# A change to a kernel

A Trainium2 kernel in raw Bass. Each change is traced through the code before it is run; then its result is given, and at the end why.

## The inputs

From the reference program:

~~~python
D_MODEL = 1024
BATCH = 1
SEQ = 128
DEPTH = 2
DEC_BATCH = 1
DEC_SEQ = 512
PAST_LEN = 128
GRID_W = 64
HEAD_DIM = 64
N_HEADS = 8
N_KV_HEADS = 2
GROUP = N_HEADS // N_KV_HEADS
ATTN_W = N_HEADS * HEAD_DIM
KV_W = N_KV_HEADS * HEAD_DIM
WINDOW = 128
BLOCK = 128
HY_W = 512
FILT_EMB = 33
FILT_BANDS = (FILT_EMB - 1) // 2
FILT_HIDDEN = 64
D_FF = 2816
CONV_W = 3
ROPE_BASE = 10000.0
LN_EPS = 1e-5
DEEPNORM_ALPHA = (2 * DEPTH) ** 0.25
DEEPNORM_BETA = (8 * DEPTH) ** -0.25
IN_COLS = ATTN_W + 2 * KV_W + 3 * HY_W + 2 * D_MODEL
SPLITS = [ATTN_W, ATTN_W + KV_W, ATTN_W + 2 * KV_W, ATTN_W + 2 * KV_W + 3 * HY_W,
          ATTN_W + 2 * KV_W + 3 * HY_W + D_MODEL]
kernel_name = 'hybrid_dit_swa_hyena_deepnorm_step'
~~~

The reference program's inputs, by name, type and shape:

~~~text
x_prompt: float32 [1, 128, 1024]
x_sample: float32 [1, 512, 1024]
cache_k: float32 [1, 2, 128, 2, 64]
cache_v: float32 [1, 2, 128, 2, 64]
c: float32 [1, 1024]
c_ctx: float32 [1024]
w_ada: float32 [2, 1024, 6144]
b_ada: float32 [2, 6144]
w_in: float32 [2, 1024, 4352]
attn_sink: float32 [2, 8]
hy_conv_w: float32 [2, 3, 1536]
hy_conv_b: float32 [2, 1536]
filt_w1: float32 [2, 33, 64]
filt_b1: float32 [2, 64]
filt_freq1: float32 [2, 64]
filt_w2: float32 [2, 64, 64]
filt_b2: float32 [2, 64]
filt_freq2: float32 [2, 64]
filt_w3: float32 [2, 64, 1024]
hy_bias: float32 [2, 512]
w_pa: float32 [2, 512, 1024]
w_pb: float32 [2, 512, 1024]
w_out: float32 [2, 1024, 1024]
ln1_g: float32 [2, 1024]
ln1_b: float32 [2, 1024]
w_up: float32 [2, 1024, 5632]
ffn_conv_w: float32 [2, 3, 2816]
ffn_conv_b: float32 [2, 2816]
w_down: float32 [2, 2816, 1024]
ln2_g: float32 [2, 1024]
ln2_b: float32 [2, 1024]
~~~

## The kernel

This version passes the check below. Parts that the changes do not touch are left out, as marked.

~~~python
import math
from contextlib import ExitStack
import numpy as np
import concourse.bass as bass
from concourse import mybir
F32 = mybir.dt.float32
F32R = mybir.dt.float32r
BF16 = mybir.dt.bfloat16
ACT = mybir.ActivationFunctionType
ALU = mybir.AluOpType
P = 128
D_MODEL, DEPTH = 1024, 2
SEQ, DEC_SEQ, PAST = 128, 512, 128
HD, NH, NKV = 64, 8, 2
HY_W, D_FF = 512, 2816
ALPHA = (2 * DEPTH) ** 0.25
LN_EPS = 1e-5
KD = D_MODEL // P
NB = (SEQ + DEC_SEQ) // P
ROW = SEQ + DEC_SEQ + 4
HALF = ROW // 2
C0, L0 = 1, SEQ + 3
CTX, LAT = slice(C0, C0 + SEQ), slice(L0, L0 + DEC_SEQ)
NFF = D_FF // P
# ... lines 25 to 30 stand in the diff
DOWN_W = FH * P
F0_BLOCKS, F1_BLOCKS = 14, 16
GEMM = ([("q", 0), ("q", 1), ("k", 0), ("v", 0)] + [("z", i) for i in range(6)]
        + [("F", 1), ("F", 0), ("I", 0), ("F", 1), ("I", 1)]
        + [x for m in range(KD) for x in (("gate", m), ("proj", m))]
# ... lines 36 to 42 left out
def width(g):
# ... lines 44 to 46 left out
    return CHUNK if kind == "I" else WIDTH[kind]
def stream():
    order = [(0, "ada", s) for s in range(ADA_FIRST)]
    for layer in range(DEPTH):
        for g in range(NG):
            order.append((layer, "g", g))
            if layer == 0:
# ... lines 54 to 75 left out
NT = 2 * (SEQ + DEC_SEQ)
PAIRS = 5
SH1, SC1, G1, SH2, SC2, G2 = (8 * _i for _i in range(6))
KEYS = [[("own", 0, 1)], [("lat", 0, 2), ("ctx", 0, 1)], [("ctx", 0, 1), ("lat", 0, 3)],
        [("ctx", 0, 1), ("lat", 1, 3)], [("ctx", 0, 1), ("lat", 2, 2)]]
# ... lines 81 to 87 stand in the diff
    qkv_mm=10, qkv_out=10, rot_mm=5, rot_out=5, vt_mm=2, vt_out=4,
    z_mm=12, z_raw=12, z_acc=12, z_out=12, xu_ready=4,
    qk_mm=40, qk_out=40, soft_m=5, exp_out=40,
    pt_mm=40, pt_act=20, pt_dve=20, pv_mm=40, osb_out=5, ot_mm=5, at_hi=5, at_lo=5,
    filt_mm=10, filt_out=10, gs_src=10, gs_hi=10, gs_ready=10, gsp_mm=10, gsp_out=10,
# ... lines 93 to 100 left out
CREDIT = dict(w_split=2, down_mm=2, m_ready=1)
# ... lines 102 to 118 left out
class Counts:
    def __init__(self, order):
        self.order = order
        self.layer, self.n = 0, {}
    def start(self, layer):
        self.layer = layer
    def raised(self, event):
        self.n[event] = self.n.get(event, 0) + 1
        return 1
    def slot_of(self, g):
        return (self.layer * NG + g) % 2
    def due(self, event, n):
        return self.layer * EVENTS[event] + CREDIT.get(event, 0) + n
    def prev(self, event, n):
        return (self.layer - 1) * EVENTS[event] + CREDIT.get(event, 0) + n
    def now(self, event):
        return CREDIT.get(event, 0) + self.n[event]
    def end(self):
        for e, n in self.n.items():
            assert e == self.order or n == DEPTH * EVENTS[e], (e, n, EVENTS[e])
# ... lines 139 to 145 stand in the diff
        sem[n] = st.enter_context(nc.semaphore(n))
# ... lines 147 to 153 stand in the diff
    ident = sb("ident", [P, P])
    rot = sb("rot", [P, P])
    ones = sb("ones", [P, P])
    mask = sb("mask", [P, 5 * P], BF16)
    h2T = sb("h2T", [P, NT])
# ... lines 159 to 161 left out
    crow = sb("cond_by_row", [P, 2, D_MODEL])
    with ExitStack() as s:
        trig = sb("trig", [P, 2, DEC_SEQ], F32, s)
    with ExitStack() as s:
        prod = sb("prod", [P, 2, HY_W], F32, s)
    with ExitStack() as s:
        hsrc = sb("h_src_rows", [P, 2, ROW], F32, s)
    with ExitStack() as s:
# ... lines 170 to 172 left out
    with ExitStack() as s:
        rows0 = sb("mod_rows_first", [P, 4 * ADA_GROUP, P], F32, s)
        xin = sb("x_in", [P, NB, D_MODEL], F32, s)
# ... lines 176 to 180 left out
    with ExitStack() as s:
        yout = sb("y_rows", [P, NB, D_MODEL], F32, s)
    with ExitStack() as s:
        vhi = sb("v_hi", [P, 10, HY_W], F32R, s)
        vlo = sb("v_lo", [P, 10, HY_W], F32R, s)
    hhi = sb("h_hi", [P, KD, ROW], F32R)
    hlo = sb("h_lo", [P, KD, ROW], F32R)
    with ExitStack() as s:
        with ExitStack() as s2:
            q = sb("q", [P, 4, ROW], F32, s2)
        ath = sb("attn_hi", [P, 4, ROW], F32R, s)
# ... lines 192 to 197 stand in the diff
        with ExitStack() as s2:
            us = sb("u_spec", [P, 2, HY_W], F32, s2)
            uctx = sb("u_context", [P, HY_W], F32, s2)
        sb("k_v_space", [P, KV_SPACE], F32, s)
        atl = sb("attn_lo", [P, 4, ROW], F32R, s)
        with ExitStack() as s2:
            mlpv = sb("mlp_vec", [P, 4], F32, s2)
            turns2 = sb("sine_turns", [P, HY_W], F32, s2)
        x0c = sb("x0c", [P, NHY, ROW], F32, s)
        xu = sb("xu", [P, NHY, ROW], F32, s)
        with ExitStack() as s2:
# ... lines 209 to 216 stand in the diff
        with ExitStack() as s2:
            hyh = sb("hy_hi", [P, NHY, ROW], F32R, s2)
            hyl = sb("hy_lo", [P, NHY, ROW], F32R, s2)
        with ExitStack() as s2:
            gsp = sb("g_spec", [P, PAIRS, 2, HY_W], F32, s2)
            with ExitStack() as s3:
                filt = sb("filter_blocks", [P, 6, HY_W], F32, s3)
            with ExitStack() as s3:
                ureg = sb("u_blocks", [P, 4, HY_W], F32, s3)
                ufold = sb("u_fold", [P, 4, HY_W], F32, s3)
            yhi = sb("y_hi", [P, 2, 2, HY_W], F32R, s2)
            ylo = sb("y_lo", [P, 2, 2, HY_W], F32R, s2)
    with ExitStack() as s:
        sb("attn_space", [P, 4 * ROW], F32, s)
        with ExitStack() as s2:
            mlb = sb("merged_lo_end", [P, 2, ROW], F32R, s2)
        sb("k_v_space2", [P, KV_SPACE], F32, s)
        with ExitStack() as s2:
            m2_mid = sb("mean_squares", [P, ROW], F32, s2)
# ... lines 236 to 239 left out
    with ExitStack() as s:
        sums = sb("sums", [P, 2, ROW], F32, s)
        sq = sb("squares", [P, 2, ROW], F32, s)
        acth = sb("act_hi", [P, FH, ROW], F32R, s)
# ... lines 244 to 251 stand in the diff
        return mla[:, d, :] if d < KD - 2 else mlb[:, d - KD + 2, :]
    gp = st.enter_context(nc.psum_tensor("gemm_psum", [P, 4, 512], F32))
    ax = st.enter_context(nc.psum_tensor("aux_psum", [P, 4, 512], F32))
    def y_banks(b):
# ... lines 256 to 299 left out
    STREAM = stream()
    STEP = {item: n for n, item in enumerate(STREAM)}
# ... lines 302 to 312 left out
    def _(sp):
        lane = Counts(None)
        due = lane.due
        sp.dma_start(cs[:, :, :], A["cond"]).then_inc(sem["cond_in"], 16)
        for n, (L, what, i) in enumerate(STREAM):
            lane.start(L)
            if n == 2:
                sp.dma_start(ident[:, :], A["ident"]).then_inc(sem["x_in"], 16)
                sp.dma_start(xin[:, 0, :], A["x_prompt"][0]).then_inc(sem["x_in"], 16)
                sp.dma_start(xin[:, 1:NB, :], A["x_sample"][0].rearrange("(b p) d -> p b d", p=P))\
                    .then_inc(sem["x_in"], 16)
# ... lines 324 to 331 stand in the diff
                    sp.wait_ge(sem["ada_t"], 4 * (ADA_LATER.index((before[0], before[2])) + 1))
                else:
                    sp.wait_ge(sem["w_split"], NG * before[0] + CREDIT["w_split"] + before[2] + 1)
            if what == "ada":
                src, w = A["ada"][i] if L == 0 and i < ADA_FIRST else A["ada_t"][L, i], CHUNK
            elif GEMM[i][0] in "FI":
# ... lines 338 to 344 stand in the diff
            dst = A["y_prompt"][0] if b == 0 else A["y_sample"][0, P * (b - 1):P * b, :]
            sp.dma_start(dst, yout[:, b, :]).then_inc(sem["y_dma"], 16)
        sp.wait_ge(sem["y_dma"], 16 * NB)
    @block.tensor
    def _(pe):
# ... lines 350 to 359 stand in the diff
        for t in range(4):
            if t >= 2:
                pe.wait_ge(sem["row_first"], t - 1)
            ada(t)
        pe.wait_ge(sem["x_in"], 16 * 3)
# ... lines 365 to 373 left out
        for n, (a, b) in enumerate(cols):
# ... lines 375 to 377 left out
            for t in range(4 + 2 * n, 6 + 2 * n):
                pe.wait_ge(sem["row_first"], t - 1)
                ada(t)
        for t in range(10, 4 * ADA_GROUP):
            pe.wait_ge(sem["row_first"], t - 1)
            ada(t)
        for t in range(4 * ADA_GROUP):
            pe.wait_ge(sem["row_first"], t + 1)
            tr(ax[:, 3, 2 * t:2 * t + 2], rows0[0:2, t, :], ident[0:2, 0:2]).then_inc(sem["col_mm"], 1)
# ... lines 387 to 389 left out
        lane = Counts(None)
        due, raised, now, slot_of = lane.due, lane.raised, lane.now, lane.slot_of
        def tile(g, c, blocks, off, moving, event, ready=None):
# ... lines 393 to 397 left out
            for kk in range(blocks):
                if ready:
                    ready(kk)
                for n, (w, lo) in enumerate(((whi[s], False), (whi[s], True), (wlo[s], False))):
# ... lines 402 to 407 left out
        def tile_half(g, c, blocks, off, moving, event, hf, ready=None):
            t, s = TILES.index((g, c)), slot_of(g)
            for kk in range(blocks):
                if ready:
                    ready(kk)
                for n, (w, lo) in enumerate(((whi[s], False), (whi[s], True), (wlo[s], False))):
# ... lines 414 to 417 left out
        def tile_both(g, c, blocks, off, moving, event, ready=None):
# ... lines 419 to 423 left out
            for kk in range(blocks):
                if ready:
                    ready(kk)
                for n, (w, lo) in enumerate(((whi[s], False), (whi[s], True), (wlo[s], False))):
# ... lines 428 to 433 left out
        def opening(g0, event, banks, free, base, between):
            for hf in range(2):
                for p_ in range(2):
                    g = g0 + p_
                    s = slot_of(g)
                    if hf == 0:
                        pe.wait_ge(sem["w_split"], due("w_split", g + 1))
                    free(hf, p_)
                    for kk in range(KD):
                        if p_ == 0:
                            pe.wait_ge(sem["h_ready"], due("h_ready", base + KD * hf + kk + 1))
                        for c in range(2):
                            for n, (w, lo) in enumerate(((whi[s], False), (whi[s], True), (wlo[s], False))):
# ... lines 447 to 453 left out
        def both(g, moving, event, ready, each=False):
# ... lines 455 to 457 left out
            for kk in range(KD):
                ready(kk)
                for c in range(2):
                    for n, (w, lo) in enumerate(((whi[s], False), (whi[s], True), (wlo[s], False))):
# ... lines 462 to 469 left out
        def h_gemm(g, tiles, event, fresh=False):
            pe.wait_ge(sem["w_split"], due("w_split", g + 1))
# ... lines 472 to 476 left out
        def qk(b, n0, n1):
            for n in range(n0, n1):
# ... lines 479 to 486 left out
                for kd, f, m in KEYS[b]:
                    rhs = {"own": lambda: k[pr, 0, CTX], "ctx": lambda: kcT[pr, :],
# ... lines 489 to 523 left out
        def spectrum(pair_, places, bank, event):
            s = slot_of(gF + 1) if pair_ < 3 else slot_of(gF if event == "gsp_mm" else gF + 3)
            nk = len(places)
            for o in range(2):
# ... lines 528 to 530 left out
                for kb, pl in enumerate(places):
                    blk = (4 * pair_ + 2 * o + kb) if pair_ < 3 else (8 * (pair_ - 3) + 4 * o + kb)
                    cols_ = slice(P * blk, P * (blk + 1))
                    for n, (w, v) in enumerate(((whi, vhi), (whi, vlo), (wlo, vhi))):
# ... lines 535 to 537 left out
        def inverse(pair_, slot, first, final):
            ys = Y_SLOT[pair_]
            pe.wait_ge(sem["y_ready"], due("y_ready", 2 * pair_ + 2))
            for j in range(NHY):
                for o in range(2):
                    at = 512 * (2 * ((pair_ - 1) % 2) + o)
                    for n, (y, w) in enumerate(((yhi, whi), (yhi, wlo), (ylo, whi))):
# ... lines 545 to 559 left out
        for L in range(DEPTH):
            lane.start(L)
            def q_free(hf, p_):
                if hf:
                    pe.wait_ge(sem["qkv_out"], due("qkv_out", 2 * p_ + 2))
                elif L:
                    for m in (KD - 2, KD - 1):
                        pe.wait_ge(sem["down_out"], lane.prev("down_out", down_i(1, m, p_)))
            def q_between(kk):
                if L and kk == 3:
                    ln_stats(1, 1, lane.prev)
# ... lines 571 to 574 left out
            for r in range(5):
# ... lines 576 to 579 left out
                src = q[:, r, LAT] if r < 4 else k[:, 0, LAT]
                mm(ax[:, r % 4, :], rot[:, :], src, start=True, stop=True).then_inc(sem["rot_mm"], raised("rot_mm"))
# ... lines 582 to 590 left out
            pe.wait_ge(sem["vt_out"], due("vt_out", 4))
# ... lines 592 to 609 left out
            for n in range(10):
# ... lines 611 to 613 left out
                mm(ax[:, n % 4, :], h2T[:, at:at + P], w3[:, HY_W * (n % 2):HY_W * (n % 2 + 1)],
                           start=True, stop=True).then_inc(sem["filt_mm"], raised("filt_mm"))
            pe.wait_ge(sem["filt_out"], due("filt_out", 10))
            pe.wait_ge(sem["w_split"], due("w_split", gF + 1))
            pe.wait_ge(sem["gs_ready"], due("gs_ready", 6))
            for p_ in GSP_PAIRS:
# ... lines 620 to 622 left out
                if p_ == 0:
                    pe.wait_ge(sem["w_split"], due("w_split", gF + 2))
# ... lines 625 to 634 left out
            for j in range(NHY):
                for o in range(2):
                    cols_ = slice(P * (12 + o), P * (13 + o))
                    for n, (y, w) in enumerate(((yhi, whi), (yhi, wlo), (ylo, whi))):
# ... lines 639 to 642 left out
            pe.wait_ge(sem["w_split"], due("w_split", gF + 3))
            inverse(1, slot_of(gF + 2), True, False)
            pe.wait_ge(sem["w_split"], due("w_split", gF + 4))
# ... lines 646 to 648 left out
            pe.wait_ge(sem["w_split"], due("w_split", gF + 5))
            inverse(3, slot_of(gF + 4), False, False)
            inverse(4, slot_of(gF + 4), False, True)
            for m in range(KD):
# ... lines 653 to 656 left out
                pe.wait_ge(sem["w_split"], due("w_split", g + 2))
# ... lines 658 to 663 left out
            for i in range(2):
                g = at_g("out", i)
                pe.wait_ge(sem["w_split"], due("w_split", g + 1))
# ... lines 667 to 670 left out
            for hf in range(2):
                for m in range(4, KD):
                    g = at_g("out", m // 2)
                    if hf == 0:
                        pe.wait_ge(sem["w_split"], due("w_split", g + 1))
# ... lines 676 to 689 left out
            for hf in range(2):
# ... lines 691 to 698 left out
                for m in range(KD - 2 if hf else KD):
                    g = at_g("down", KD * hf + m)
                    pe.wait_ge(sem["w_split"], due("w_split", g + 1))
                    tile_both(g, 0, FH, 0, a_mov, "down_mm", a_in if m == 0 else None)
            for hf in range(2):
                for m in range(KD - 2, KD):
                    g = at_g("down", KD + m)
                    if hf == 0:
                        pe.wait_ge(sem["w_split"], due("w_split", g + 1))
# ... lines 708 to 713 left out
        lane.end()
# ... lines 715 to 723 left out
    def _(act):
        lane = Counts("act_order")
        due, raised, now, slot_of = lane.due, lane.raised, lane.now, lane.slot_of
        run = nc.scalar.activation
        act.wait_ge(sem["cond_in"], 16)
        run(cs[:, :, :], cs[:, :, :], ACT.Silu).then_inc(sem["cond_ready"], 1)
        def first_rows(a, b):
            for t in range(a, b):
                act.wait_ge(sem["ada_mm"], t + 1)
                run(rows0[0:2, t, :], gp[0:2, t % 2, ADA_AT:ADA_AT + P], ACT.Copy).then_inc(sem["row_first"], 1)
        def sine(i):
# ... lines 735 to 737 left out
            run(dst[:, a:b], dst[:, a:b], ACT.Sin).then_inc(sem["mlp_sin"], 1)
        first_rows(0, 6)
        for i in range(3):
            first_rows(6 + 2 * i, 8 + 2 * i)
            sine(i)
        first_rows(12, 16)
        def split(g):
# ... lines 745 to 757 stand in the diff
        def soft(b):
            nk = len(key_blocks[b]) * P
            act.wait_ge(sem["soft_m"], due("soft_m", b + 1))
            run(small[:, 32:40], small[:, 24:32], ACT.Exp).then_inc(sem["act_order"], raised("act_order"))
            for n in range(NH):
                run(sc[:, n, 0:nk], sc[:, n, 0:nk], ACT.Exp, bias=small[:, 16 + n:17 + n],
                       scale=HD ** -0.5, accum_out=small[:, 40 + n:41 + n]).then_inc(sem["exp_out"], raised("exp_out"))
        def tpv(b):
            nk = len(key_blocks[b]) * P
            for n in range(0, NH, 2):
# ... lines 768 to 770 left out
                run(pt[:, 0, 0:nk], ax[:, 0, 0:nk], ACT.Copy).then_inc(sem["pt_act"], raised("pt_act"))
            act.wait_ge(sem["ot_mm"], due("ot_mm", b + 1))
            run(ath[:, :, tok(b)], ax[:, 3, :].rearrange("p (j t) -> p j t", j=4), ACT.Copy).then_inc(sem["at_hi"], raised("at_hi"))
        def square(w, m, h=None):
# ... lines 775 to 780 left out
            run(dst, x[:, m, cols_], ACT.Square).then_inc(sem["sq_out"], raised("sq_out"))
        def mean_square(w, h):
            act.wait_ge(sem["mean_mm"], due("mean_mm", 2 * w + h + 1))
            run((m2_mid, m2_last)[w][:, half(h)], ax[:, h, 0:HALF], ACT.Square, scale=1 / D_MODEL)\
                .then_inc(sem["mean_sq"], raised("mean_sq"))
        def root_rows(w, h):
            act.wait_ge(sem["ln_var"], due("ln_var", 2 * w + h + 1))
            r = ax[:, 2 + h, 0:HALF]
            run(r, r, ACT.Sqrt).then_inc(sem["ln_sqrt"], raised("ln_sqrt"))
        def h_make(base, h, d, sh, sc_):
            if d >= 2:
                act.wait_ge(sem["h_ready"], due("h_ready", base + KD * h + d - 1))
            for gr, a, b in groups(h):
                run(hsrc[:, d % 2, a:b], x[:, d, a:b], ACT.Identity, bias=mod[:, sh + d, gr:gr + 1],
                    scale=mod[:, sc_ + d, gr:gr + 1]).then_inc(sem["act_order"], raised("act_order"))
            act.wait_ge(sem["act_order"], now("act_order"))
            run(hhi[:, d, half(h)], hsrc[:, d % 2, half(h)], ACT.Copy).then_inc(sem["h_hi"], raised("h_hi"))
        def up_gate(jj, src, raw_to, acc_to):
            run(raw_to, src, ACT.Copy).then_inc(sem["up_raw"], raised("up_raw"))
            run(acc_to, src, ACT.Identity, bias=parc("ff_b", jj), scale=parc("ff_w", 3 * jj + 1))\
# ... lines 801 to 804 left out
        def up_finish(jj):
            sl = jj % 2
            act.wait_ge(sem["up_taps"], due("up_taps", jj + 1))
            run(ga[:, sl, :], ga[:, sl, :], ACT.Gelu).then_inc(sem["up_gelu"], raised("up_gelu"))
# ... lines 809 to 811 left out
        def q_half(t, h):
            act.wait_ge(sem["qkv_mm"], due("qkv_mm", 4 * h + t + 1))
            run(q[:, t, half(h)], gp[:, 2 * (t % 2) + t // 2, 0:HALF], ACT.Copy).then_inc(sem["qkv_out"], raised("qkv_out"))
        for L in range(DEPTH):
            lane.start(L)
# ... lines 817 to 844 left out
            for t in range(4, 6):
                act.wait_ge(sem["qkv_mm"], due("qkv_mm", t + 5))
                dst = k[:, 0, :] if t == 4 else vrow
                run(two(dst), pair(t), ACT.Copy).then_inc(sem["qkv_out"], raised("qkv_out"))
            if L == 0:
                sine(5)
                act.wait_ge(sem["cond_rows_in"], 16)
                run(crow[:, :, :], crow[:, :, :], ACT.Silu).then_inc(sem["cond_rows"], 1)
            for i in range(6):
                split(5 + i)
                for c in range(2):
# ... lines 856 to 861 left out
                    src = pair(t)
                    run(two(zt[:, c, :]), src, ACT.Copy).then_inc(sem["z_raw"], raised("z_raw"))
                    dst = ca[:, c, :] if i < 4 else x0c[:, 2 * (i - 4) + c, :]
                    zi = (4 + i, 8 + i)[c] if i < 4 else 2 * (i - 4) + c
                    run(two(dst), src, ACT.Identity, bias=parc("hy_b", zi),
                           scale=parc("hy_w", 3 * zi + 1)).then_inc(sem["z_acc"], raised("z_acc"))
                if i == 0:
                    act.wait_ge(sem["vt_mm"], due("vt_mm", 1))
                    run(vtok[:, 1:NB, :], ax[:, 1, :].rearrange("p (b t) -> p b t", t=P), ACT.Copy).then_inc(sem["vt_out"], raised("vt_out"))
                    act.wait_ge(sem["vt_mm"], due("vt_mm", 2))
                    run(vtok[:, 0, :], ax[:, 2, 0:P], ACT.Copy).then_inc(sem["vt_out"], raised("vt_out"))
                    run(kcT[:, :], ax[:, 2, P:2 * P], ACT.Copy).then_inc(sem["vt_out"], raised("vt_out"))
                    run(kout[:, :], ax[:, 2, 2 * P:3 * P], ACT.Copy).then_inc(sem["vt_out"], raised("vt_out"))
# ... lines 875 to 883 left out
            for b in range(NB):
                act.wait_ge(sem["ut_mm"], due("ut_mm", b + 1))
                run(ureg[:, b - 1, :] if b else uctx[:, :], gp[:, b % 4, :], ACT.Copy).then_inc(sem["ut_out"], raised("ut_out"))
            def u_hi(a, b):
                for n in range(a, b):
                    src = ureg[:, n, :] if n < 4 else uctx[:, :] if n == 4 else ufold[:, n - 5, :]
                    hi(vhi[:, US_V[n], :], src, *(("ut_out", 5) if n < 5 else ("us_src", n - 4)), "us_hi")
            for r in range(10):
                act.wait_ge(sem["gsp_mm"], due("gsp_mm", r + 1))
                run(gsp[:, GSP_PAIRS[r // 2], r % 2, :], ax[:, r % 4, :], ACT.Copy).then_inc(sem["gsp_out"], raised("gsp_out"))
# ... lines 894 to 898 left out
            for p_ in range(PAIRS):
                for o in range(2):
# ... lines 901 to 904 left out
                    run(us[:, o, :], gp[:, r % 4, :], ACT.Copy).then_inc(sem["usp_out"], raised("usp_out"))
# ... lines 906 to 918 left out
            for d in range(KD):
                if d >= 2:
                    act.wait_ge(sem["hg_ready"], due("hg_ready", d - 1))
                for gr, cols_ in enumerate((CTX, LAT)):
                    run(hsrc[:, d % 2, cols_], x[:, d, cols_], ACT.Identity, bias=mod[:, SH1 + d, gr:gr + 1],
                        scale=mod[:, SC1 + d, gr:gr + 1]).then_inc(sem["act_order"], raised("act_order"))
                act.wait_ge(sem["act_order"], now("act_order"))
                run(hhi[:, d, :], hsrc[:, d % 2, :], ACT.Copy).then_inc(sem["h_hi"], raised("h_hi"))
            split(gF + 6)
            for m in range(KD):
# ... lines 929 to 931 left out
                for c in range(2):
# ... lines 933 to 935 left out
                    run(two(gates[:, c, :]), pair(t), ACT.Sigmoid).then_inc(sem["gate_out"], raised("gate_out"))
# ... lines 937 to 1000 left out
            if L + 1 < DEPTH:
                act.wait_ge(sem["ada_t"], 4 * len(ADA_LATER))
            mean_square(1, 0)
            root_rows(1, 0)
            if L + 1 < DEPTH:
                act.wait_ge(sem["mod_next"], L + 1)
                act.wait_ge(sem["pads_h"], due("pads_h", 4))
                for d in range(KD):
                    act.wait_ge(sem["ln_norm"], due("ln_norm", 2 * KD + d + 1))
                    h_make(H_NEXT, 0, d, SH1, SC1)
                    if d == 1:
                        square(1, KD - 2, 1)
                        lane.start(L + 1)
                        split(0)
                        lane.start(L)
                    if d == 5:
                        square(1, KD - 1, 1)
                lane.start(L + 1)
                split(1)
                lane.start(L)
                mean_square(1, 1)
                root_rows(1, 1)
                for d in range(KD):
                    act.wait_ge(sem["ln_norm"], due("ln_norm", 3 * KD + d + 1))
                    h_make(H_NEXT, 1, d, SH1, SC1)
                    if d == 2 or d == KD - 1:
                        lane.start(L + 1)
                        for t in ((0, 1) if d == 2 else (2, 3)):
                            q_half(t, 0)
                        lane.start(L)
            else:
                for h in range(2):
# ... lines 1033 to 1035 left out
                    for d in range(KD):
                        act.wait_ge(sem["ln_norm"], due("ln_norm", (2 + h) * KD + d + 1))
                        run(x[:, d, half(h)], x[:, d, half(h)], ACT.Identity, bias=parc("ln2_b", d),
# ... lines 1039 to 1041 left out
        lane.end()
        for b in range(NB):
            act.wait_ge(sem["y_mm"], b + 1)
            run(yout[:, b, 512:1024], y_banks(b)[:, 1, :], ACT.Copy).then_inc(sem["y_out_act"], 1)
    @block.vector
    def _(dve):
        lane = Counts("dve_order")
        due, raised, now, slot_of = lane.due, lane.raised, lane.now, lane.slot_of
        V = nc.vector
        TT, TS, STT = V.tensor_tensor, V.tensor_scalar, V.scalar_tensor_tensor
        for n in ("w_split", "m_ready"):
# ... lines 1053 to 1081 left out
        n_ord[0] += 2
        b_ada = lambda v: par[:, PAR["b_ada"] + KD * v:PAR["b_ada"] + KD * (v + 1)]
        def modulation(v, sums_, bias):
            STT(mod[:, KD * v:KD * (v + 1), :], sums_.rearrange("p (j g) -> p j g", g=2),
                float(v in (1, 4)), bias.unsqueeze(2).to_broadcast([P, KD, 2]), ALU.add, ALU.add).then_inc(sem["mod_done"], raised("mod_done"))
# ... lines 1087 to 1093 stand in the diff
                        dve.wait_ge(sem["ada_t"], k_ - 1)
                    k_ += 1
# ... lines 1096 to 1102 stand in the diff
                    dve.wait_ge(sem["ada_t"], k_)
                    modulation(t // KD, mod[:, t + 1 - KD:t + 1, :].rearrange("p j g -> p (j g)"), b_ada(t // KD))
# ... lines 1105 to 1111 stand in the diff
        def h_lo_row(d):
            lo(hlo[:, d, :], hsrc[:, d % 2, :], hhi[:, d, :], "h_hi", 2 * KD + d + 1, "hg_ready")
        def over_norm(v, g, b, event, by):
            tmp = small[:, 48:64].rearrange("p (j g) -> p j g", g=2)
            wide = lambda ap: ap.unsqueeze(2).to_broadcast([P, KD, 2])
            sh, sc_ = mod[:, KD * v:KD * (v + 1), :], mod[:, KD * (v + 1):KD * (v + 2), :]
            TT(tmp, sc_, wide(b), ALU.mult).then_inc(sem["dve_order"], raised("dve_order"))
            dve.wait_ge(sem["dve_order"], now("dve_order"))
            TT(sh, sh, tmp, ALU.add).then_inc(sem["dve_order"], raised("dve_order"))
            TT(sc_, sc_, wide(g), ALU.mult).then_inc(sem[event], by)
# ... lines 1122 to 1128 left out
        def conv(i):
            dve.wait_ge(sem["z_acc"], due("z_acc", 2 * i + 2))
            if i < 4:
# ... lines 1132 to 1134 left out
                TT(xu[:, i, :], ca[:, 0, :], ca[:, 1, :], ALU.mult).then_inc(sem["xu_ready"], raised("xu_ready"))
# ... lines 1136 to 1139 left out
        def rope(r):
# ... lines 1141 to 1144 left out
            TT(row, row, trig[:, 0, :], ALU.mult).then_inc(sem["dve_order"], raised("dve_order"))
            TT(tmp, ax[:, r % 4, :], trig[:, 1, :], ALU.mult).then_inc(sem["dve_order"], raised("dve_order"))
            dve.wait_ge(sem["dve_order"], now("dve_order"))
            TT(row, row, tmp, ALU.add).then_inc(sem["rot_out"], raised("rot_out"))
# ... lines 1149 to 1156 left out
        def soft(b):
# ... lines 1158 to 1169 left out
            TT(small[:, 24:32], sink, small[:, 8:16], ALU.subtract).then_inc(sem["soft_m"], raised("soft_m"))
        def tpv(b):
            nk = len(key_blocks[b]) * P
            dve.wait_ge(sem["exp_out"], due("exp_out", NH * (b + 1)))
            TT(small[:, 48:56], small[:, 40:48], small[:, 32:40], ALU.add).then_inc(sem["dve_order"], raised("dve_order"))
# ... lines 1175 to 1194 left out
            TT(osb[:, :].rearrange("p (n d) -> p n d", d=HD),
# ... lines 1196 to 1200 left out
            TT(atl[:, :, tok(b)], ax[:, 3, :].rearrange("p (j t) -> p j t", j=4),
                  f32(ath[:, :, tok(b)]), ALU.subtract).then_inc(sem["at_lo"], raised("at_lo"))
# ... lines 1203 to 1217 left out
        def sum2(w, m, h=None):
# ... lines 1219 to 1222 left out
            if m == 1:
                STT(sums[:, 1, cols_], sums[:, 1, cols_], LN_EPS * D_MODEL / P, sq[:, 1, cols_], ALU.add, ALU.add)\
                    .then_inc(sem["sum2_out"], raised("sum2_out"))
            else:
                TT(sums[:, 1, cols_], sums[:, 1, cols_], sq[:, m % 2, cols_], ALU.add).then_inc(sem["sum2_out"], raised("sum2_out"))
        def ln_rstd(w, h):
# ... lines 1229 to 1231 left out
            STT(r, r, 1 / D_MODEL, (m2_mid, m2_last)[w][:, half(h)], ALU.mult, ALU.subtract)\
# ... lines 1233 to 1239 left out
        def centre(w, h, d):
            STT(x[:, d, half(h)], ax[:, h, 0:HALF], -1 / D_MODEL, x[:, d, half(h)], ALU.mult, ALU.add)\
                .then_inc(sem["ln_mid"], raised("ln_mid"))
        def ln_mul(w, h, d):
# ... lines 1244 to 1246 left out
            TT(x[:, d, half(h)], x[:, d, half(h)], ax[:, 2 + h, 0:HALF], ALU.mult).then_inc(sem["ln_norm"], raised("ln_norm"))
# ... lines 1248 to 1253 left out
        def up_mul(jj):
# ... lines 1255 to 1257 left out
            if jj < 2:
                TT(ga[:, sl, half(0)], ga[:, sl, half(0)], gp[:, 2 + jj, 0:HALF], ALU.mult).then_inc(sem["dve_order"], raised("dve_order"))
                TT(ga[:, sl, half(1)], ga[:, sl, half(1)], ax[:, 2 * jj, 0:HALF], ALU.mult).then_inc(sem["up_out"], raised("up_out"))
            else:
                TT(two(ga[:, sl, :]), two(ga[:, sl, :]), pair(TILES.index((at_g("up", jj), 1))), ALU.mult)\
                    .then_inc(sem["up_out"], raised("up_out"))
            lo(actl[:, jj % FH, :], ga[:, sl, :], acth[:, jj % FH, :], "act_hi", jj + 1, "act_ready")
        for L in range(DEPTH):
            lane.start(L)
            dve.wait_ge(sem["params_in"], due("params_in", 16))
            if L == 0:
                dve.wait_ge(sem["col_mm"], 4 * ADA_GROUP)
# ... lines 1270 to 1297 left out
            for n in range(10):
                dve.wait_ge(sem["filt_mm"], due("filt_mm", n + 1))
                dve.wait_ge(sem["win_in"], due("win_in", 16 * (1 if n < 4 else n // 2)))
                TT(prod[:, n % 2, :], ax[:, n % 4, :], filt[:, 2 + n % 4, :], ALU.mult).then_inc(sem["filt_out"], raised("filt_out"))
# ... lines 1302 to 1306 left out
                TT(ssum[b], prod[:, 0, :], prod[:, 1, :], ALU.add).then_inc(sem[event], raised(event))
                TT(dreg[:, :], prod[:, 0, :], prod[:, 1, :], ALU.subtract).then_inc(sem["gs_src"], raised("gs_src"))
# ... lines 1309 to 1314 left out
            for n in range(4):
                a, b, op = ((0, 2, ALU.add), (1, 3, ALU.add), (0, 2, ALU.subtract), (1, 3, ALU.subtract))[n]
                TT(prod[:, n % 2, :], ssum[a], ssum[b], op).then_inc(sem["gs_src"], raised("gs_src"))
# ... lines 1318 to 1320 left out
            for n in range(4):
                a, b, op = ((0, 2, ALU.add), (1, 3, ALU.add), (0, 2, ALU.subtract), (1, 3, ALU.subtract))[n]
                TT(ufold[:, n, :], ureg[:, a, :], ureg[:, b, :], op).then_inc(sem["us_src"], raised("us_src"))
            for n in range(9):
                if n == 4:
                    split(gF + 2)
                src = ureg[:, n, :] if n < 4 else uctx[:, :] if n == 4 else ufold[:, n - 5, :]
                if n == 5:
                    dve.wait_ge(sem["us_src"], now("us_src"))
                lo(vlo[:, US_V[n], :], src, vhi[:, US_V[n], :], "us_hi", n + 1, "us_ready")
            for p_ in range(PAIRS):
# ... lines 1332 to 1334 left out
                TT(prod[:, 0, :], us[:, 0, :], gr, ALU.mult).then_inc(sem["dve_order"], raised("dve_order"))
                TT(prod[:, 1, :], us[:, 1, :], gi, ALU.mult).then_inc(sem["dve_order"], raised("dve_order"))
                dve.wait_ge(sem["dve_order"], now("dve_order"))
                TT(us[:, 0, :], us[:, 0, :], gi, ALU.mult).then_inc(sem["dve_order"], raised("dve_order"))
                TT(us[:, 1, :], us[:, 1, :], gr, ALU.mult).then_inc(sem["dve_order"], raised("dve_order"))
                dve.wait_ge(sem["dve_order"], now("dve_order"))
                real = p_ < 2
                TT(us[:, 0, :], us[:, 0, :], us[:, 1, :], ALU.add).then_inc(sem["dve_order" if real else "y_src"], raised("dve_order" if real else "y_src"))
# ... lines 1343 to 1346 left out
                TT(us[:, 1, :], prod[:, 0, :], prod[:, 1, :], ALU.subtract).then_inc(sem["dve_order" if real else "y_src"], raised("dve_order" if real else "y_src"))
# ... lines 1348 to 1353 left out
                if p_ == 1:
# ... lines 1355 to 1359 left out
                    TT(xu[:, :, CTX], xu[:, :, CTX], x0c[:, :, CTX], ALU.mult).then_inc(sem["dve_order"], raised("dve_order"))
# ... lines 1361 to 1364 left out
            for d in range(KD):
# ... lines 1366 to 1371 left out
                if d >= KD - NHY:
                    j = d - KD + NHY
                    dve.wait_ge(sem["dve_order"], now("dve_order"))
                    TT(xu[:, j, LAT], xu[:, j, LAT], x0c[:, j, LAT], ALU.mult).then_inc(sem["hy_src"], raised("hy_src"))
# ... lines 1376 to 1378 left out
            for m in range(KD):
# ... lines 1380 to 1382 left out
                if L == 0:
                    if m == 0:
                        dve.wait_ge(sem["cond_rows"], 1)
                    for to, c in ADA_SLOTS[g]:
                        ada_t(to, c)
                split(g + 2)
                for c in range(2):
                    dve.wait_ge(sem["gate_out"], due("gate_out", 2 * m + c + 1))
                    dve.wait_ge(sem["proj_mm"], due("proj_mm", 2 * m + c + 1))
                    TT(two(gates[:, c, :]), two(gates[:, c, :]), pair(TILES.index((g + 1, c))), ALU.mult).then_inc(sem["proj_out"], raised("proj_out"))
                dve.wait_ge(sem["proj_out"], now("proj_out"))
                TT(gates[:, 0, :], gates[:, 0, :], gates[:, 1, :], ALU.add).then_inc(sem["m_src"], raised("m_src"))
# ... lines 1395 to 1437 left out
            for hf in range(2):
                for j in range(0 if hf else 2, FH):
# ... lines 1440 to 1445 left out
                    if L == 0:
                        for to, c in ADA_SLOTS[g]:
                            ada_t(to, c)
                if hf == 0:
                    dve.wait_ge(sem["mod_done"], now("mod_done"))
                for m in range(KD - 2 * hf):
# ... lines 1452 to 1458 left out
                    if L == 0:
                        for to, c in ADA_SLOTS.get(g, []):
                            ada_t(to, c)
                    if hf and m == 1 and L + 1 < DEPTH:
                        dve.wait_ge(sem["b_next_in"], 16 * (L + 1))
                        dve.wait_ge(sem["ada_t"], 4 * len(ADA_LATER))
# ... lines 1465 to 1478 left out
            for d in range(KD):
# ... lines 1480 to 1482 left out
                if d == 2 and following:
                    lane.start(L + 1)
                    split(0)
                    lane.start(L)
# ... lines 1487 to 1490 left out
            if following:
                lane.start(L + 1)
                split(1)
                lane.start(L)
# ... lines 1495 to 1497 left out
        lane.end()
# ... lines 1499 to 1502 left out
    def _(pool):
        lane = Counts("pool_order")
        due, raised, now, slot_of = lane.due, lane.raised, lane.now, lane.slot_of
# ... lines 1506 to 1512 left out
                    G.memset(b[:, :, a:e], 0.0).then_inc(sem[event if n == 0 else "pool_order"], raised(event if n == 0 else "pool_order"))
# ... lines 1514 to 1519 left out
        def h_lo(base, h, d):
            n = base + KD * h + d + 1
            pool.wait_ge(sem["h_hi"], due("h_hi", n + KD if base else n))
            G.tensor_tensor(hlo[:, d, half(h)], hsrc[:, d % 2, half(h)], f32(hhi[:, d, half(h)]), ALU.subtract)\
# ... lines 1524 to 1532 left out
        for L in range(DEPTH):
            lane.start(L)
# ... lines 1535 to 1547 left out
            pool.wait_ge(sem["vt_out"], due("vt_out", 4))
            pool.dma_start(A["out_k"][L], kout[:, :]).then_inc(sem["kv_dma"], 16)
# ... lines 1550 to 1605 left out
        lane.end()
# ... lines 1607 to 1616 left out
    kk = np.arange(SEQ // 2)
# ... lines 1618 to 1649 left out
def _shape_constants():
# ... lines 1651 to 1668 left out
    def times(L):
# ... lines 1670 to 1674 left out
        rates = np.abs(np.linspace(math.log(1e-2) / 1.5, math.log(1e-2) / 0.3, HY_W, dtype=np.float32))
# ... lines 1676 to 1688 left out
def _layouts(i):
# ... lines 1690 to 1692 left out
        d, kk, n = w.shape
# ... lines 1694 to 1698 left out
    qw = qw.reshape(D, D_MODEL, NH, HD)[:, :, heads].reshape(D, D_MODEL, 512)
    out["w_q"] = chunks(qw, 2)
    out["w_k"], out["w_v"] = chunks(rest[..., 0:P], 1), chunks(rest[..., P:2 * P], 1)
    z = rest[..., 2 * P:2 * P + 3 * HY_W].reshape(D, D_MODEL, 12, P)
    order = [t for n in range(4) for t in (4 + n, 8 + n)] + [0, 1, 2, 3]
    out["w_z"] = chunks(z[:, :, order].reshape(D, D_MODEL, 12 * P), 2)
    ga = rest[..., 2 * P + 3 * HY_W:].reshape(D, D_MODEL, 2, KD, P)
    out["w_gate"] = chunks(ga.transpose(0, 1, 3, 2, 4).reshape(D, D_MODEL, 16 * P), 2)
    pa = np.asarray(i["w_pa"]).reshape(D, NH, HD, D_MODEL)[:, heads].reshape(D, 512, D_MODEL)
    out["w_proj"] = chunks(np.concatenate([pa, np.asarray(i["w_pb"])], axis=1), 1)
    out["w_out"] = chunks(np.asarray(i["w_out"]), 2)
    up = np.asarray(i["w_up"]).reshape(D, D_MODEL, 2, NFF, P).transpose(0, 1, 3, 2, 4)
    out["w_up"] = chunks(up.reshape(D, D_MODEL, 2 * D_FF), 2)
    down = np.asarray(i["w_down"]).reshape(D, 2, D_FF // 2, D_MODEL)
    out["w_down"] = np.ascontiguousarray(np.concatenate([chunks(down[:, 0], 1), chunks(down[:, 1], 1)], axis=1))
    w_ada = np.asarray(i["w_ada"])
    out["ada"] = chunks(w_ada[:1, :, :2 * D_MODEL], 2)[0]
    w_t = w_ada.transpose(0, 2, 1).reshape(D, ADA_STEPS, 2, P, D_MODEL)
    out["ada_t"] = np.ascontiguousarray(w_t.transpose(0, 1, 3, 2, 4)).reshape(D, ADA_STEPS, P, CHUNK)
# ... lines 1718 to 1727 left out
    out["cond_rows"] = np.ascontiguousarray(np.broadcast_to(c2.T, (P, 2, D_MODEL)))
# ... lines 1729 to 1732 left out
    w3 = np.zeros((D, P, 2 * HY_W), np.float32)
# ... lines 1734 to 1736 left out
    out["w2"], out["w3"] = w2, w3
    out["mlpv"] = np.ascontiguousarray(np.stack(
        [np.asarray(i[n]).reshape(-1) for n in ("filt_b1", "filt_freq1", "filt_b2", "filt_freq2")], axis=1))
    out["x_prompt"], out["x_sample"] = np.asarray(i["x_prompt"]), np.asarray(i["x_sample"])
    return out
# ... lines 1742 to 1748 stand in the diff
    outs = {"y_prompt": (1, SEQ, D_MODEL), "y_sample": (1, DEC_SEQ, D_MODEL),
            "out_k": (DEPTH, SEQ, NKV * HD), "out_v": (DEPTH, SEQ, NKV * HD)}
    for n, s in outs.items():
        A[n] = nc.dram_tensor("res_" + n, s, F32, kind="ExternalOutput").ap()
    _program(nc, A)
# ... lines 1754 to 1756 left out
~~~

## The check

Each version is built for the chip and then run in the instruction-level simulator with its race detector on. The run must end, and the outputs must be finite and agree with the reference within bounds. A version can fail by a data race, a semaphore race, a deadlock, NaN or inf, wrong values, a read of memory that it has not written, or a refusal by the build. The simulator fills memory that was never written with NaN and refuses most reads of bytes that still belong to an earlier tile.

## Change 1, to the kernel above

~~~diff
--- before.py
+++ after.py
@@ -25,6 +25,7 @@
 FH = NFF // 2
 NHY = HY_W // P
 CHUNK = 2048
+RAWS = 3
 ADA_STEPS = 6 * D_MODEL // 256
 ADA_FIRST = 2 * D_MODEL // 256
 ADA_GROUP = D_MODEL // 256
@@ -81,7 +82,7 @@
 MASK_AT = [0, 2, 0, 0, 0]
 TWO_PI_PARTS = (6.28125, 0.0019350051879882812, 3.0199159819120541e-07)
 MAGIC = 12582912.0
-KV_SPACE = 3 * HY_W
+KV_SPACE = 3 * HY_W + 16
 EVENTS = dict(
     params_in=16, trig_in=16, w3_in=16, win_in=16 * 4, mod_done=6, w_hi=NG, w_split=NG,
     h_hi=5 * KD, h_ready=4 * KD, hg_ready=KD, x_scaled=2 * KD,
@@ -139,7 +140,7 @@
 def _program(nc, A):
     st = ExitStack()
     sem = {n: st.enter_context(nc.semaphore(n)) for n in EVENTS}
-    for n in ("raw0", "raw1", "ada_mm", "row_first", "col_mm", "ada_t",
+    for n in ("raw0", "raw1", "raw2", "ada_mm", "row_first", "col_mm", "ada_t",
               "cond_rows_in", "cond_rows", "b_next_in", "cond_in", "x_in", "consts_in", "x_zero",
               "cond_ready", "mod_next", "aff_ffn", "aff_next", "x_norm", "x_tr", "x_row", "mlp_mm", "mlp_arg", "mlp_sin", "mlp_order", "mask_done",
               "y_mm", "y_out", "y_out_act", "y_dma"):
@@ -147,7 +148,7 @@
     def sb(name, shape, dt=F32, where=st):
         return where.enter_context(nc.sbuf_tensor(name, shape, dt))
     x = sb("x", [P, KD, ROW])
-    raw = [sb(f"w_raw{i}", [P, CHUNK]) for i in range(2)]
+    raw = [sb(f"w_raw{i}", [P, CHUNK]) for i in range(RAWS)]
     whi = [sb(f"w_hi{i}", [P, CHUNK], F32R) for i in range(2)]
     wlo = [sb(f"w_lo{i}", [P, CHUNK], F32R) for i in range(2)]
     par = sb("par", [P, -(-NPAR // 16) * 16])
@@ -192,6 +193,8 @@
         with ExitStack() as s2:
             k = sb("k", [P, 1, ROW], F32, s2)
             vtok = sb("v_tok", [P, NB, P], F32, s2)
+            kcT = sb("kcT", [P, P], F32, s2)
+            kout = sb("k_out", [P, P], F32, s2)
         with ExitStack() as s2:
             send = sb("filter_sums_end", [P, 2, HY_W], F32, s2)
             dreg = sb("d_block", [P, HY_W], F32, s2)
@@ -209,8 +212,6 @@
             sc = sb("scores", [P, NH, 4 * P], F32, s2)
             pt = sb("p_t", [P, 2, 4 * P], F32, s2)
             osb = sb("o_sb", [P, 4 * P], F32, s2)
-            kcT = sb("kcT", [P, P], F32, s2)
-            kout = sb("k_out", [P, P], F32, s2)
             zt = sb("z_rows", [P, 2, ROW], F32, s2)
             ca = sb("z_acc", [P, 2, ROW], F32, s2)
             w3 = sb("w3", [P, 2 * HY_W], F32, s2)
@@ -244,8 +245,6 @@
         actl = sb("act_lo", [P, FH, ROW], F32R, s)
         gz = sb("gate_rows", [P, 2, ROW], F32, s)
         ga = sb("gate_acc", [P, 2, ROW], F32, s)
-        with ExitStack() as s2:
-            sb("cond_space", [P, 2, D_MODEL], F32, s2)
         m2_last = sb("mean_squares_end", [P, ROW], F32, s)
     ssum = [filt[:, 0, :], filt[:, 1, :], send[:, 0, :], send[:, 1, :]]
     def mlo(d):
@@ -324,8 +323,8 @@
                 for dst, src in ((feat, "feat"), (w1, "w1"), (w2, "w2"), (mlpv, "mlpv"), (rot, "rot"),
                                  (ones, "ones"), (mask_in, "mask")):
                     sp.dma_start(dst[:, :], A[src]).then_inc(sem["consts_in"], 16)
-            if n >= 2:
-                before = STREAM[n - 2]
+            if n >= RAWS:
+                before = STREAM[n - RAWS]
                 if before[1] == "ada" and before[0] == 0 and before[2] < ADA_FIRST:
                     sp.wait_ge(sem["ada_mm"], 2 * (before[2] + 1))
                 elif before[1] == "ada":
@@ -338,7 +337,7 @@
                 src, w = A["".join(map(str, GEMM[i]))], width(i)
             else:
                 src, w = A["w_" + GEMM[i][0]][L, GEMM[i][1]], width(i)
-            sp.dma_start(raw[n % 2][:, 0:w], src).then_inc(sem[f"raw{n % 2}"], 16)
+            sp.dma_start(raw[n % RAWS][:, 0:w], src).then_inc(sem[f"raw{n % RAWS}"], 16)
         for b in range(NB):
             sp.wait_ge(sem["y_out"], b + 1)
             sp.wait_ge(sem["y_out_act"], b + 1)
@@ -350,10 +349,10 @@
         pe.sem_inc(sem["down_mm"], CREDIT["down_mm"])
         def ada(t):
             n = STEP[(0, "ada", t // 2)]
-            pe.wait_ge(sem[f"raw{n % 2}"], 16 * (n // 2 + 1))
+            pe.wait_ge(sem[f"raw{n % RAWS}"], 16 * (n // RAWS + 1))
             for kk in range(KD):
                 last = mm(gp[0:2, t % 2, ADA_AT:ADA_AT + P], cs[:, kk, :],
-                          raw[n % 2][:, P * (KD * (t % 2) + kk):P * (KD * (t % 2) + kk + 1)],
+                          raw[n % RAWS][:, P * (KD * (t % 2) + kk):P * (KD * (t % 2) + kk + 1)],
                           start=kk == 0, stop=kk == KD - 1)
             last.then_inc(sem["ada_mm"], 1)
         pe.wait_ge(sem["cond_ready"], 1)
@@ -745,13 +744,13 @@
             s = slot_of(g)
             n = width(g)
             st_ = STEP[(lane.layer, "g", g)]
-            act.wait_ge(sem[f"raw{st_ % 2}"], 16 * (st_ // 2 + 1))
+            act.wait_ge(sem[f"raw{st_ % RAWS}"], 16 * (st_ // RAWS + 1))
             if g >= 2:
                 ev, m = chunk_done[g - 2]
                 act.wait_ge(sem[ev], due(ev, m))
             else:
                 act.wait_ge(sem["down_mm"], due("down_mm", g - 1))
-            run(whi[s][:, 0:n], raw[st_ % 2][:, 0:n], ACT.Copy).then_inc(sem["w_hi"], raised("w_hi"))
+            run(whi[s][:, 0:n], raw[st_ % RAWS][:, 0:n], ACT.Copy).then_inc(sem["w_hi"], raised("w_hi"))
         def hi(dst, src, ready, n, event):
             act.wait_ge(sem[ready], due(ready, n))
             run(dst, src, ACT.Copy).then_inc(sem[event], raised(event))
@@ -1087,7 +1086,7 @@
         def ada_t(to, c):
             n = STEP[(to, "ada", c)]
             k_ = 4 * ADA_LATER.index((to, c))
-            dve.wait_ge(sem[f"raw{n % 2}"], 16 * (n // 2 + 1))
+            dve.wait_ge(sem[f"raw{n % RAWS}"], 16 * (n // RAWS + 1))
             for t in (2 * c, 2 * c + 1):
                 for gr in range(2):
                     if k_ >= 2:
@@ -1096,7 +1095,7 @@
                     late = to and t >= G2
                     dst = small[:, 2 * (t - G2) + gr:2 * (t - G2) + gr + 1] if late else mod[:, t, gr:gr + 1]
                     V.tensor_tensor_reduce(out=ax[:, 2 * gr:2 * gr + 2, :].rearrange("p a b -> p (a b)"),
-                                           in0=raw[n % 2][:, D_MODEL * (t % 2):D_MODEL * (t % 2 + 1)],
+                                           in0=raw[n % RAWS][:, D_MODEL * (t % 2):D_MODEL * (t % 2 + 1)],
                                            in1=crow[:, gr, :], scale=1.0, scalar=0.0, op0=ALU.mult,
                                            op1=ALU.add, accum_out=dst).then_inc(sem["ada_t"], 1)
                 if t % KD == KD - 1 and to == 0:
@@ -1105,7 +1104,7 @@
         def split(g):
             s, n = slot_of(g), width(g)
             dve.wait_ge(sem["w_hi"], due("w_hi", g + 1))
-            TT(wlo[s][:, 0:n], raw[STEP[(lane.layer, "g", g)] % 2][:, 0:n], f32(whi[s][:, 0:n]), ALU.subtract).then_inc(sem["w_split"], raised("w_split"))
+            TT(wlo[s][:, 0:n], raw[STEP[(lane.layer, "g", g)] % RAWS][:, 0:n], f32(whi[s][:, 0:n]), ALU.subtract).then_inc(sem["w_split"], raised("w_split"))
         def lo(dst, src, hi_, event_hi, n, event):
             dve.wait_ge(sem[event_hi], due(event_hi, n))
             TT(dst, src, f32(hi_), ALU.subtract).then_inc(sem[event], raised(event))
@@ -1742,7 +1741,7 @@
 def kernel(**inputs):
     import concourse.bacc as bacc
     from concourse.bass_utils import run_bass_kernel_spmd
-    nc = bacc.Bacc("TRN2", target_bir_lowering=False, num_devices=1, dynamic_dma_scratch_size=4096)
+    nc = bacc.Bacc("TRN2", target_bir_lowering=False, num_devices=1, dynamic_dma_scratch_size=1024)
     arrays = {**_layouts(inputs), **_shape_constants()}
     A = {n: nc.dram_tensor("in_" + n, a.shape, mybir.dt.from_np(a.dtype), kind="ExternalInput").ap()
          for n, a in arrays.items()}
~~~

### Trace

1. The hunks, in order.
 - `RAWS = 3` is a new constant.
 - `KV_SPACE` goes from 1536 to 1552 floats. It sizes `k_v_space` and `k_v_space2`.
 - Semaphore `raw2` is added.
 - `raw` becomes three [P, 2048] fp32 buffers.
 - `kcT` and `kout` join the scope of `k` and `vtok`.
 - They leave the scope of `sc`, `pt`, `osb`, so `zt`, `ca` and `w3` move down.
 - `cond_space` goes from the scope before `m2_last`.
 - The sync lane releases by `STREAM[n - RAWS]` and loads `raw[n % RAWS]`.
 - `ada` (PE), ACT `split`, DVE `ada_t` and DVE `split` index by `RAWS`.
 - `dynamic_dma_scratch_size` goes from 4096 to 1024.

2. First trips of the ring. n=0,1,2 load raw0, raw1, raw2 with no wait. n=3 waits for `STREAM[0]`, `ada_mm >= 2*(0+1)` = 2, which both matmul groups of step 0 (t=0,1) raise. It then writes raw[0]. PE `ada(6)` has n=3 and waits raw0 >= 16*(3//3+1)=32. `ada(0)` waits raw0 >= 16. n=7 uses raw1 and waits for step 4, `ada_mm >= 10`; its reader waits raw1 >= 48, and loads 1, 4, 7 give exactly 48.

3. Middle and last trips. Item n in slot n%3 is load number n//3+1 on its semaphore, so every wait of the form `16 * (n // RAWS + 1)` matches for any n. Could two DMAs in flight share one semaphore, which the Trainium skill's DMA page warns about? Load n+3 is issued only after n's consumers have signalled, and those consumers first waited for the full count of n. There is one DMA in flight per semaphore, so no early completion of n+3 can meet the wait for n.

4. Are both readers of a weight chunk finished before its slot is reloaded? ACT reads raw for `whi` and raises `w_hi`. DVE waits `due("w_hi", g + 1)`, reads raw for `wlo` and raises `w_split`. The sync lane waits `NG * before[0] + CREDIT["w_split"] + before[2] + 1`, the completion count of that same split. For the later ada chunks it waits `4 * (ADA_LATER.index(...) + 1)`, and `ada_t` raises four per chunk (two t by two gr). Both close.

5. Can the deeper ring deadlock? Issue of n now needs release of n-3 and earlier, a weaker condition than release of n-2. `whi`/`wlo` keep two slots and their waits by `chunk_done[g - 2]` and `down_mm` are untouched. `slot_of` is still modulo 2 and the indices of `whi` do not use `RAWS`. Every printed raw index is converted. No new cycle appears.

6. Other loads of the sync lane are tied to stream position. The `n == 2` loads precede the release test, so they were never guarded by it. The constants block also stands before the test, and its printed targets are initial constants. Its trip is `n == 2` too. The earlier issue of weight loads touches only `raw`.

7. Size of the K/V scope. `k` is 644 floats, `vtok` 640, `kcT` 128, `kout` 128: 1540. With starts rounded to 32 bytes: 2592+2560+512+512 = 6176 bytes; rounded to 64: 2624+2560+1024 = 6208 bytes. The reservation is 1552*4 = 6208. It fits either way, so `atl` does not overlap `kout`. The sibling scopes (`send`+`dreg`, `us`+`uctx`) are 1536 floats. `k_v_space2` grows alike.

8. New aliases of `kcT` and `kout`. With 32-byte rounding, `kcT` lies at floats 1288..1415 and `kout` at 1416..1543, over `dreg` and `uctx` (1024..1535). Could `dreg` or `uctx` overwrite `kcT` while attention reads it? `vtok` ends at 1287, so its blocks 3 and 4 already overlapped both. The last attention block reads those vtok blocks by `("ctx", 0, 1), ("lat", 2, 2)`, and its scores, which read `kcT`, must exist before its pv product. An order that protects vtok from `dreg` therefore protects `kcT`. In the other direction, `vtok[:, 1:NB, :]` is written before `kcT` on ACT and overlaps the same old buffers, so its ordering carries over to both new writes.

9. `kout` has another reader: `pool.dma_start(A["out_k"][L], kout[:, :]).then_inc(sem["kv_dma"], 16)`. Formerly `kout` sat at floats 5760..5887 of the scratch, inside `filt` block 1 and `ureg` block 1. So a completion wait before `ssum[1]` had to exist. Now the first writer is `TT(dreg[:, :], prod[:, 0, :], prod[:, 1, :], ALU.subtract)`, two filter pairs earlier. Does the `kv_dma` wait precede it? The waits stand in omitted lines. `out_v` may give a similar need for the K/V region, but its source is not printed. A wait before the whole filter loop covers this; one placed only before `ssum[1]` would not. This remains open and is not established as a fault.

10. Shifted scratch. `sc` 4096, `pt` 1024, `osb` 512 end at 5632. `zt` is 5632..6919, `ca` 6920..8207, `w3` 8208..9231. Does `w3`, read by PE during the filter products, now meet `filt`, which DVE and the window DMA write? `filt` is 5120+3072, ending at 8192. 8208 is above that, so they stay disjoint by 16 floats. `ufold` (7168..9215) and `ylo` met `w3` before as well, in the same blocks 2 and 3. `zt` overlapped `filt` and `ureg` before, `ca` overlapped `filt`, and both are used only in the z stage.

11. `w3` against the feed-forward scope, in case layer 1's load runs early. The scratch base is 2576+1552+2576+2576+2576 = 11856, so `w3` starts at 20064. `sums`, `sq`, `acth`, `actl`, `gz`, `ga`, `m2_last` add 1288+1288+7084+7084+1288+1288+644 = 19964. They remain disjoint. `cond_space` was already closed before `m2_last` was allocated, so `m2_last` keeps its place, and `crow` has its own storage.

12. Space. The ring adds 8192 bytes. The peak of these scopes falls from 21368 floats (with `cond_space`) to 21088, 1120 bytes, and DMA scratch falls 3072. The net growth is 4000 bytes. The printed large buffers are `x` 20608, raw 24576, whi/wlo 32768, squares 1536, mask 1280, `h2T` 5120, `crow` 8192, hhi/hlo 41216 and the scope peak 84352: 219648. A 5152-byte `hsrc` region is likely on top, giving 224800. The limit with 1024 scratch is about 228,200. The remaining bytes, about 3,400, must hold `par`, `mod`, `small`, `cs` and anything omitted. The printed uses suggest about 2 KB, but the full total cannot be formed. The Trainium skill does not say how small the descriptor scratch may be for the pool DMAs here.

13. Weighing. The ring is consistent at every printed use, and the moved scratch closes by address. The riskiest new access is the `kout` DMA read beneath the later `dreg` write. Its deciding wait is omitted, though the old alias with `filt` block 1 already required one close by. For `kcT`, the riskiest access whose lines are printed, the vtok alias with `dreg` closes it. Second is space, tight but apparently fitting. A pass is the forecast, with a data race on `kout` as the leading alternative.

Verdict before the run: it passes the check (chance of passing: 75 in 100).

### Result

The version passed the check. It also gave the right result on a Trainium2 chip.

## Why change 1 passed

A near version failed with a data race:

~~~text
RaceCondition: Single-core race (core 0)
WRITE(k_out) without proper synchronization with prior op WRITE(attn_lo) which is Pool instruction #32, but this WRITE is only synchronized with Pool instructions through #26.
Prior Instruction I-19667 :  PL Memset out=[dt.float32@attn_lo_set:[[2576, 128], [644, 4]]] mode=Const constant=0  update:S[pool_order]++1
Current Instruction I-14437 : ACT Activation out=[dt.float32@k_out_set:[[128, 128], [1, 128]]] in=[dt.float32@aux_psum_set+1280:[[2048, 128], [1, 128]], 0, 1, 0] func=ActivationFunctionType.Copy  update:S[vt_out]++1
~~~

From that version to this one:

~~~diff
--- before.py
+++ after.py
@@ -83,5 +83,5 @@
 TWO_PI_PARTS = (6.28125, 0.0019350051879882812, 3.0199159819120541e-07)
 MAGIC = 12582912.0
-KV_SPACE = 3 * HY_W
+KV_SPACE = 3 * HY_W + 16
 EVENTS = dict(
     params_in=16, trig_in=16, w3_in=16, win_in=16 * 4, mod_done=6, w_hi=NG, w_split=NG,
~~~

The easiest break was the K/V region. `kcT` and `kout` now follow `k` and `vtok`. That is 644 + 640 + 128 + 128 = 1540 floats, or 6160 bytes before any rounding of starts, against the old reservation `3 * HY_W` = 1536 floats, 6144 bytes. `sb("k_v_space", [P, KV_SPACE], F32, s)` fixes where `attn_lo` begins, so with 1536 the end of `kout` lies over the first floats of `attn_lo`. The line `KV_SPACE = 3 * HY_W + 16` reserves 1552 floats, 6208 bytes, which holds the four tensors with starts rounded to 32 or to 64 bytes.

The near version differs only in lacking the `+ 16`. Its message names exactly this pair: the Pool memset I-19667 on `attn_lo`, whose pattern [644, 4] touches one pad column of each of the four rows, and the ACT copy I-14437 into `k_out`. ACT was synchronised with Pool only through #26, and the memset is #32. Nothing had to order them while the buffers were disjoint. The deciding rule comes from the code (stacked scopes with a hand-sized reservation) and the message.

The ring also holds: each printed raw access uses `RAWS`, and `sp.wait_ge` waits for the release of item n - 3 before its slot is reloaded.

The trace in hindsight. The forecast was right. Step 7 decided it: 6176 or 6208 bytes against 6208 reserved, so `atl` stays clear of `kout`, which is the pair that the near version's message names. Steps 2 to 4 close the ring of three buffers.



Step 9 rested on left-out waits around `kv_dma`; the pass settles in the simulator that the `kout` DMA read and later writes there are ordered. Step 12 guessed the unprinted buffers. The build and the run settle that the space and the 1024 scratch suffice for this kernel, and the chip run gave the right result.

To carry over. When buffers move into a scope whose size is held by a separate hand-written reservation, add up the new members with rounded starts against that reservation, and name the tensor that begins right after it.
